# A change to a kernel

A Trainium2 kernel in Tile. Each change is traced through the code before it is run; then its result is given, and at the end why.

## The inputs

From the reference program:

~~~python
D_MODEL = 1024
BATCH = 1
SEQ = 1024
DEPTH = 1
HEAD_DIM = 64
N_ATTN_HEADS = 8
N_GMLP_GROUPS = 8
D_ATTN = N_ATTN_HEADS * HEAD_DIM
D_GMLP = N_GMLP_GROUPS * HEAD_DIM
D_MIX = D_ATTN + D_GMLP
D_IN = 3 * D_ATTN + 2 * D_GMLP
DILATIONS = ((128, 1), (512, 4), (2048, 16))
ROPE_THETA = 500000.0
ROPE_DIM = HEAD_DIM // 4
CHUNK = 128
D_FF = 2816
CONV_WIDTH = 3
D_PLE = 256
LN_EPS = 1e-5
ALPHA = (2.0 * DEPTH) ** 0.25
BETA = (8.0 * DEPTH) ** -0.25
NEG_INF = -1e30
kernel_name = "hybrid_dilated_attn_gmlp_deepnorm_layer"
_first_inputs = setup_inputs
_narrow_inputs = setup_inputs
~~~

The reference program's inputs, by name, type and shape:

~~~text
x: float32 [1, 1024, 1024]
p: float32 [1, 1, 1024, 256]
positions: int32 [1, 1024]
w_in: float32 [1, 1024, 2560]
ln_z_g: float32 [1, 512]
ln_z_b: float32 [1, 512]
w_s: float32 [1, 8, 128, 128]
b_s: float32 [1, 8, 128]
w_o: float32 [1, 1024, 1024]
ln1_g: float32 [1, 1024]
ln1_b: float32 [1, 1024]
w_ff_a: float32 [1, 1024, 2816]
w_ff_b: float32 [1, 1024, 2816]
conv_w: float32 [1, 3, 2816]
conv_b: float32 [1, 2816]
w_ff_down: float32 [1, 2816, 1024]
ln2_g: float32 [1, 1024]
ln2_b: float32 [1, 1024]
w_ple_gate: float32 [1, 1024, 1024]
b_ple_gate: float32 [1, 1024]
w_ple_in: float32 [1, 256, 1024]
ln3_g: float32 [1, 1024]
ln3_b: float32 [1, 1024]
~~~

## The kernel

This version passes the check below. Parts that the changes do not touch are left out, as marked.

~~~python
import collections
import math
from contextlib import ExitStack
import concourse.bass as bass
import concourse.tile as tile
from concourse import mybir
from concourse._compat import with_exitstack
import concourse._compat as _compat
def _warn_once_fixed(msg, *args, **kwargs):
    kwargs.pop("level", None)
    pass
_compat.warn_once_per_call_stack = _warn_once_fixed
# ... lines 13 to 22 left out
OP = mybir.AluOpType
PSUM = bass.MemoryType.PSUM
DRAM = bass.MemoryType.DRAM
S = 1024
DM = 1024
NT = S // 128
KB = DM // 128
H = 8
# ... lines 31 to 36 left out
EPS = 1e-5
# ... lines 38 to 45 left out
def hybrid_layer(ctx, tc, x, xT, pT, pos, w_in, ln_z_g, ln_z_b, w_sT, b_sT, w_o,
# ... lines 47 to 49 left out
    PE, ACT, DVE, POOL, SP = nc.tensor, nc.scalar, nc.vector, nc.gpsimd, nc.sync
    ctx.enter_context(tc.manual_schedule())
    consts = ctx.enter_context(tc.tile_pool(name="consts", bufs=1))
    pool = ctx.enter_context(tc.tile_pool(name="pool", bufs=1))
    small = ctx.enter_context(tc.tile_pool(name="small", bufs=2))
    dram = ctx.enter_context(tc.tile_pool(name="dram", bufs=1, space=DRAM))
    def big(shape, dt, name):
        return pool.tile(shape, dt, name=name, tag="L", bufs=3)
    def page(shape, dt, name):
        return pool.tile(shape, dt, name=name, tag="pg", bufs=24)
    def wpage(shape, dt, name):
        return pool.tile(shape, dt, name=name, tag="w", bufs=12)
    def rawpage(shape):
        return pool.tile(shape, F32, name="raw", tag="raw", bufs=2)
# ... lines 64 to 73 left out
    def ps1(tag):
        if tag == "T":
            tag = ("D1", "B", "B")[n_t[0] % 3]
            n_t[0] += 1
        if tag == "P":
            return psL[0].tile([128, 512], F32, name=tag, tag=tag, bufs=4)
        if tag in ("S", "O"):
            return psL[0].tile([128, 512], F32, name=tag, tag=tag, bufs=2)
        return psR.tile([128, 512], F32, name=tag, tag=tag, bufs=2 if tag == "B" else 1)
    def psA(name):
        return psL[0].tile([128, 1024], F32, name=name, tag="A", bufs=2)
    def psB(name):
        return ps1("B")
    def psD(name):
        n_d[0] += 1
        return ps1(f"D{(n_d[0] + 1) % 2}")
    def copy(eng, dst, src):
        if eng is ACT:
            ACT.activation(dst, src, AF.Copy)
        else:
            eng.tensor_copy(dst, src)
    def split(hi, lo, src, hi_eng=ACT, lo_eng=DVE):
        copy(hi_eng, hi, src)
        lo_eng.tensor_tensor(lo, src, hi.bitcast(F32), OP.subtract)
    def load_w(src, shape, name, hi_eng=ACT, lo_eng=POOL, parts=1, alloc=wpage):
        raw = rawpage(shape)
        hi = alloc(shape, F32R, name + "h")
        lo = alloc(shape, F32R, name + "l")
        n = shape[1] // parts
        for q in range(parts):
            SP.dma_start(raw[:, q * n:(q + 1) * n], src[:, q * n:(q + 1) * n])
        for q in range(parts):
            sl = slice(q * n, (q + 1) * n)
            split(hi[:, sl], lo[:, sl], raw[:, sl], hi_eng, lo_eng)
        return hi, lo
    def mm3(ps, sh, sl, mh, ml, first, last, chain=False):
        PE.matmul(ps, sh, mh, start=first, stop=False, skip_group_check=chain)
        PE.matmul(ps, sh, ml, start=False, stop=False, skip_group_check=chain)
        PE.matmul(ps, sl, mh, start=False, stop=last, skip_group_check=chain)
    def bcast(dst, vec, n, eng=SP):
        eng.dma_start(dst, bass.AP(tensor=vec.tensor, offset=vec.offset, ap=[[0, 128], [1, n]]))
        return dst
    ctx.callback(close_psum)
    psum_left("psA1")
    ident = consts.tile([128, 128], F32, name="ident")
    mask = consts.tile([128, S], F32, name="mask")
    bs = consts.tile([128, H], F32, name="bs")
    warm = wpage([128, 512], mybir.dt.bfloat16, "warm")
    DVE.memset(warm, 0.0)
    neg = consts.tile([128, 5], F32, name="neg")
    negone, neghalf = neg[:, 0:4], neg[:, 4:5]
    POOL.memset(negone, -1.0)
    POOL.memset(neghalf, -0.5)
    cos_t = consts.tile([128, NT, 8], F32, name="cos_t")
    sin_t = consts.tile([128, NT, 8], F32, name="sin_t")
    def ln_stats(src, n, eps=EPS):
        nch = n // 512
        st = small.tile([128, 2, 6], F32, name="st", bufs=2)
        for c in range(nch):
            DVE.bn_stats(st[:, c, :], src[:, c * 512:(c + 1) * 512])
        return ln_rs(st[:, 0:nch, :], eps)
    def ln_rs(st, eps):
        mv = small.tile([128, 2], F32, name="mv", bufs=3)
        DVE.bn_aggr(mv, st)
        rs = small.tile([128, 1], F32, name="rs", bufs=3)
        DVE.tensor_scalar(rs, mv[:, 1:2], eps, None, op0=OP.add)
        POOL.tensor_tensor(rs, rs, neghalf, OP.pow)
        return mv, rs
    def ln_dve(dst, src, mv, rs, g_bc, b_bc):
        DVE.scalar_tensor_tensor(dst, src, mv[:, 0:1], g_bc, op0=OP.subtract, op1=OP.mult)
        DVE.scalar_tensor_tensor(dst, dst, rs[:, 0:1], b_bc, op0=OP.mult, op1=OP.add)
    def ln_act_pool(dst, src, mv, rs, g_bc, b_bc):
        nb = small.tile([128, 1], F32, name="nb", bufs=2)
        DVE.scalar_tensor_tensor(nb, mv[:, 0:1], -1.0, rs, op0=OP.mult, op1=OP.mult)
        ACT.activation(dst, src, AF.Identity, bias=nb[:, 0:1], scale=rs[:, 0:1])
        POOL.tensor_tensor(dst, dst, g_bc, OP.mult)
# ... lines 150 to 169 stand in the diff
            self.done = []
        def load(self, n=1):
            for _ in range(n):
                self.done.append(load_w(self.srcs[len(self.done)], self.shape, self.name, lo_eng=self.lo_eng))
        def __getitem__(self, k):
# ... lines 175 to 233 stand in the diff
            ml = W[k // 2][1][:, k % 2, :]
            for t in range(2):
                i = 2 * j + t
                mm3(pa[:, t * 512:(t + 1) * 512], xs(xh, k, i), xs(xl, k, i), mh, ml, k == 0, k == KB - 1)
            yield
# ... lines 239 to 245 stand in the diff
            psv = ps.rearrange("p (c d) -> p c d", c=4)
            cs, gs = slice(4 * ch, 4 * ch + 4), slice(g * 64, (g + 1) * 64)
            mm3(psv, wsh[:, g, :], wsl[:, g, :], znh[:, cs, gs], znl[:, cs, gs], True, True)
            uv = u[:, cs, gs]
            DVE.scalar_tensor_tensor(uv, psv, bs[:, g:g + 1], uv, op0=OP.add, op1=OP.mult)
            yield
    gms = {}
    def gm_T(i):
        gt = psB("gt")
        for k in range(4):
            PE.transpose(gt[:, k * 128:(k + 1) * 128], u[:, i, k * 128:(k + 1) * 128], ident)
        gm = page([128, 2, 512], F32R, "gm")
        split(gm[:, 0, :], gm[:, 1, :], gt)
        gms[i] = gm
    def wo_mm(ps, a, hf, WO):
        cs = slice(hf * 512, (hf + 1) * 512)
        for k in range(4):
# ... lines 263 to 270 stand in the diff
                next(g)
                next(gg)
                next(gg)
                if n % 2:
                    WOL.load(1)
            run(gg)
            next(g)
            next(g)
            WOL.load(1)
            gm_T(0)
            next(g)
            gm_T(1)
        run(g)
        if j == 0:
            wsr = rawpage([128, H, 128])
            SP.dma_start(wsr, w_sT)
            POOL.affine_select(wsr, wsr, pattern=[[0, H], [1, 128]], compare_op=OP.is_ge, fill=0.0,
                               base=0, channel_multiplier=-1)
            wsh = wpage([128, H, 128], F32R, "wsh")
            wsl = wpage([128, H, 128], F32R, "wsl")
# ... lines 291 to 304 stand in the diff
            xsl = xr[:, hf * 512:(hf + 1) * 512]
# ... lines 306 to 317 stand in the diff
            SP.dma_start(posi, pos)
            bcast(inv, c_inv, 8)
# ... lines 320 to 326 stand in the diff
    DVE.tensor_tensor(ang, posf[:, :, None].to_broadcast([128, NT, 8]),
                      inv[:, None, :].to_broadcast([128, NT, 8]), OP.mult)
    for sc in (1024.0, 1.0):
        DVE.tensor_scalar(nn, ang, 1.0 / (2.0 * math.pi * sc), MAGIC, op0=OP.mult, op1=OP.add)
        DVE.tensor_scalar(nn, nn, -MAGIC, None, op0=OP.add)
        for cc in TWO_PI:
            DVE.scalar_tensor_tensor(ang, nn, -cc * sc, ang, op0=OP.mult, op1=OP.add)
    DVE.tensor_scalar(ang, ang, PI_CLAMP, -PI_CLAMP, op0=OP.min, op1=OP.max)
    ACT.activation(sin_t, ang, AF.Sin)
    DVE.tensor_scalar(nn, ang, -1.0, None, op0=OP.mult)
    DVE.tensor_tensor(nn, nn, ang, OP.max)
    DVE.tensor_scalar(nn, nn, -1.0, math.pi / 2, op0=OP.mult, op1=OP.add)
    ACT.activation(cos_t, nn, AF.Sin)
    KE = big([128, 4, S], F32R, "KE")
    KO = big([128, 4, S], F32R, "KO")
    VL = big([128, 4, H, 128], F32R, "VL")
    VP = {}
    def vs(kb):
        if kb < 4:
            return VL[:, kb]
# ... lines 347 to 364 stand in the diff
        sb = sin_t[:, 2 * j:2 * j + 2, None, :].to_broadcast([128, 2, H, 8])
        r = page([128, 4, 2, H, 8], F32, "rt")
        x1 = tv[:, :, :, 0:8]
        x2 = tv[:, :, :, 8:16]
        POOL.tensor_tensor(r[:, 0], x1, cb, OP.mult)
        POOL.tensor_tensor(r[:, 1], x2, sb, OP.mult)
        POOL.tensor_tensor(r[:, 2], x2, cb, OP.mult)
        POOL.tensor_tensor(r[:, 3], x1, sb, OP.mult)
        POOL.tensor_tensor(x1, r[:, 0], r[:, 1], OP.subtract)
        POOL.tensor_tensor(x2, r[:, 2], r[:, 3], OP.add)
    def tok_T(tok, t, tag="B"):
        kt = ps1(tag)
        for k in range(4):
            PE.transpose(kt[:, k * 128:(k + 1) * 128], tok[:, t, k * 128:(k + 1) * 128], ident)
        return kt.rearrange("p (a b) -> p a b", a=4)
    def k_post(j, tok, t):
        kt = tok_T(tok, t)
        ts = slice((2 * j + t) * 128, (2 * j + t + 1) * 128)
        copy(ACT, KE[0:64, :, ts], kt[0:64])
        copy(ACT, KO[64:128, :, ts], kt[64:128])
        DVE.tensor_tensor(KE[64:128, :, ts], kt[0:64], KE[0:64, :, ts].bitcast(F32), OP.subtract)
        DVE.tensor_tensor(KO[0:64, :, ts], kt[64:128], KO[64:128, :, ts].bitcast(F32), OP.subtract)
    QE, QO, QLE, QLO = {}, {}, {}, {}
    q_lows = []
    def zero_q_lows():
        e, o = page([128, 4, 256], F32R, "qle"), page([128, 4, 256], F32R, "qlo")
        POOL.memset(e[64:128].bitcast(F32), 0.0)
        POOL.memset(o[0:64].bitcast(F32), 0.0)
        q_lows.append((e, o))
    def q_post(j, t):
        tok = q_toks[j]
        if t == 0:
# ... lines 397 to 400 left out
            QLE[j], QLO[j] = q_lows.pop()
        qe, qo, qle, qlo = QE[j], QO[j], QLE[j], QLO[j]
        kt = tok_T(tok, t, "T")
        ts = slice(t * 128, (t + 1) * 128)
        copy(ACT, qe[0:64, :, ts], kt[0:64])
        copy(ACT, qo[64:128, :, ts], kt[64:128])
        copy(ACT, qo[0:64, :, ts], kt[64:128])
        def rest():
            copy(DVE, qe[64:128, :, ts], kt[0:64])
            DVE.tensor_tensor(qle[0:64, :, ts], kt[0:64], qe[0:64, :, ts].bitcast(F32), OP.subtract)
            DVE.tensor_tensor(qlo[64:128, :, ts], kt[64:128], qo[64:128, :, ts].bitcast(F32), OP.subtract)
        return rest
    W = Wk
    Wq = group(0)
    post = None
    for j in range(4):
        pa = psA("kps")
        g = dense_pair(j, W, pa)
        if post is not None:
            for t in range(2):
                for _ in range(5 - 3 * t):
                    next(g)
                k_post(*post, t)
        run(g)
        if j == 1:
            Wq.load(2)
        if j == 3:
            Wq.load(2)
        tok = page([128, 2, 512], F32, "tok")
        ACT.activation(tok.rearrange("p a b -> p (a b)"), pa, AF.Copy)
        rope(tok, j)
        post = (j, tok)
    W = Wq
    q_toks = {}
    def q_dense(j):
        tok = page([128, 2, 512], F32, "tok")
        for t in range(2):
            ps = ps1("O") if j == 1 and t == 1 else ps1("D0")
            i = 2 * j + t
            for k in range(KB):
                mm3(ps, xs(xh, k, i), xs(xl, k, i), W[k // 2][0][:, k % 2, :], W[k // 2][1][:, k % 2, :],
                    k == 0, k == KB - 1)
                if k % 2 == 1 and k < KB - 1:
                    yield
            ACT.activation(tok[:, t, :], ps, AF.Copy, scale=0.125)
            yield
        rope(tok, j)
        q_toks[j] = tok
    pa = psA("qps")
    g = dense_pair(0, W, pa)
    for t in range(2):
        for _ in range(5 - 3 * t):
            next(g)
        k_post(*post, t)
    run(g)
    zero_q_lows()
    q_toks[0] = page([128, 2, 512], F32, "tok")
    ACT.activation(q_toks[0].rearrange("p a b -> p (a b)"), pa, AF.Copy, scale=0.125)
# ... lines 459 to 461 left out
    def load_wou():
        for k in range(4):
            raw = rawpage([128, DM])
            hi = wpage([128, DM], F32R, "wouh")
            lo = wpage([128, DM], F32R, "woul")
            WOU.append((hi, lo))
            SP.dma_start(raw, w_o[k])
            if k:
                yield
            for hf in range(2):
                cs = slice(hf * 512, (hf + 1) * 512)
                copy(ACT, hi[:, cs], raw[:, cs])
                yield
                POOL.tensor_tensor(lo[:, cs], raw[:, cs], hi[:, cs].bitcast(F32), OP.subtract)
            if k == 0:
                yield
# ... lines 478 to 480 left out
    def unit_PV(I, h, m, pt):
        st = unit_state[I, h]
        if m == 0:
            st["o"] = ps1("O")
        o = st["o"]
        if m == 0 and h % 2:
            rb = rbs.pop((I, h // 2))
            for part in range(2):
                PE.transpose(o[:, 256 + part * 128:384 + part * 128], rb[:, part, :], ident)
        for kb in (2 * m, 2 * m + 1):
            full = kb <= 2 * I
            src = (kb - 2 * m) * 256
            osl = o[:, 0:256] if full else o[:, 128:256]
            wd = 256 if full else 128
            v = vs(kb)[:, h, :]
            for hl in range(2):
                PE.matmul(osl, v, pt[:, hl, src:src + wd], start=kb == 0 and hl == 0,
                          stop=kb == 2 * I + 1 and hl == 1)
    def unit_out(I, h):
        st = unit_state.pop((I, h))
        o = st["o"]
        p, odd = divmod(h, 2)
# ... lines 503 to 513 left out
    def ln1_gen(i, quick):
        xr = x1[i]
        st = small.tile([128, 2, 6], F32, name="st", bufs=2)
# ... lines 517 to 539 left out
        ACT.activation(xr, xr, AF.Identity, bias=nb[:, 0:1], scale=rs[:, 0:1])
# ... lines 541 to 548 left out
    sides = []
# ... lines 550 to 556 left out
    def early_mix(I):
        mh, ml = mix_hl[I] = mix_pages()
# ... lines 559 to 561 left out
    def wo_up(I):
# ... lines 563 to 566 left out
        mh, ml = mix_hl.pop(I, None) or mix_pages()
        for t in range(2):
            xr = x1[2 * I + t] = page([128, DM], F32, "x1")
# ... lines 570 to 576 left out
        for t in range(2):
            xr = x1[2 * I + t]
# ... lines 579 to 600 left out
    def unit_S(I, h, chunk):
        part, c0, w_, last, off = chunk
        st = unit_state.setdefault((I, h), {})
        n = (2 * I + part + 1) * 128
        p, odd = divmod(h, 2)
# ... lines 606 to 609 left out
        if part == 0 and c0 == 0:
# ... lines 611 to 613 left out
            st["nmx"] = small.tile([128, 4], F32, name="nmx", bufs=5)
# ... lines 615 to 632 left out
        dst = st[part][:, c0:c0 + w_]
# ... lines 634 to 637 left out
    def unit_exp(I, h, part):
        st = unit_state[I, h]
        ACT.activation(st[part], st[part], AF.Exp, bias=st["m", part], scale=-1.0,
                       accum_out=st["den"][:, part, h % 2:h % 2 + 1])
# ... lines 642 to 645 left out
    def unit_T(I, h, m):
        st = unit_state[I, h]
# ... lines 648 to 653 left out
        for n, (part, kb) in enumerate(blocks):
# ... lines 655 to 667 left out
        for _ in range(k):
# ... lines 669 to 731 left out
    class XOp:
        def __init__(self, alloc):
            self.hl = alloc()
        def dst(self, hl, j):
# ... lines 736 to 750 left out
    def t_pair(eng, j):
        e, o = x1[2 * j], x1[2 * j + 1]
        t = tc12[j] = page([128, DM], F32, "tc12")
        eng.tensor_tensor(t[:, 0:512], o[:, 0:512], e[:, 0:512], OP.subtract)
        eng.tensor_tensor(t[:, 512:1024], o[:, 512:1024], t[:, 0:512], OP.subtract)
    def t_pair2(eng, j):
        o = x1[2 * j + 1]
        eng.tensor_tensor(o[:, 0:512], o[:, 512:1024], o[:, 0:512], OP.subtract)
    def t_pair3(eng, j):
        e = x1[2 * j]
        eng.tensor_tensor(e[:, 512:1024], e[:, 512:1024], tc12[j][:, 512:1024], OP.subtract)
    def op_src(op, j):
        if op == "B11":
            return x1[2 * j][:, 0:512]
        if op in ("B21", "T4"):
# ... lines 766 to 770 left out
        return tc12[j][:, 0:512] if op == "T1" else tc12[j][:, 512:1024]
    def op_T(op, j, tag="B", defer=False):
        if op not in xops:
            xops[op] = XOp(op_alloc[op])
        ps = ps1(tag)
        src = op_src(op, j)
        for k in range(4):
            PE.transpose(ps[:, k * 128:(k + 1) * 128], src[:, k * 128:(k + 1) * 128], ident)
        pv = ps.rearrange("p (a b) -> p a b", a=4)
        his, los = xops[op].dst(0, j), xops[op].dst(1, j)
        for hi, sl in his:
            copy(ACT, hi, pv[:, sl])
        def sub():
            for (hi, sl), (lo, _) in zip(his, los):
                DVE.tensor_tensor(lo, pv[:, sl], hi.bitcast(F32), OP.subtract)
        if defer:
            later.append(sub)
        else:
            sub()
    def xt_gen():
        for j in range(2):
            for op in ("B11", "B21"):
                op_T(op, j, tag="S", defer=True)
                yield "stop"
# ... lines 795 to 797 left out
    for _ in range(3):
        next(g1_)
    rest = q_post(0, 0)
    next(g1_)
    rest()
    rest = q_post(0, 1)
    next(g1_)
    rest()
    next(g1_)
    queue.extend([g1_, q_dense(2), q_dense(3)])
    wou = load_wou()
    for _ in range(3):
        next(wou)
    def at_12():
        pump(20)
        sides.append(wou)
    def at_17():
        while next(wou, "end") != "end":
            pass
        rate[0] = 2
        queue.append(wo_up(0))
    def at_20():
        queue.append(wo_up(1))
    def at_25():
        rate[0] = 1
        queue.append(wo_up(2))
    raws = {}
    def load_raw(w, g, e):
        src = w_a if w == 0 else w_b
        r = rawpage([128, DM]) if e == 0 else wpage([128, DM], F32, "wraw")
        SP.dma_start(r, src[2 * g + e])
        raws[w, e] = r
    def early_raw():
        for w in range(2):
            load_raw(w, 0, 0)
    def at_30():
# ... lines 834 to 843 stand in the diff
    cw = mask[:, 0:NF * 4].rearrange("p (f c) -> p f c", c=4)
    SP.dma_start(cw, conv)
    SEQ = ("A11", "A12", "S1", "S2", "S3", "S4", "A22")
    XOPS = ("B11", "B21", "T1", "T2", "T3", "B22", "T4")
    wops, s24 = {}, {}
    LO, HI = slice(0, 512), slice(512, 1024)
    def prep_s(w, eng):
        r0, r1 = raws[w, 0], raws[w, 1]
# ... lines 852 to 857 stand in the diff
        g, r = divmod(q, 14)
        p, w = divmod(r, 2)
# ... lines 860 to 872 stand in the diff
        split(t[:, 0].rearrange("p a b -> p (a b)"), t[:, 1].rearrange("p a b -> p (a b)"), src[0][:, src[1]],
              ACT, eng)
        wops[q] = t
        if op == "S3" and g + 1 < NG:
            load_raw(w, g + 1, 0)
        if op == "A22" and g + 1 < NG:
            load_raw(w, g + 1, 1)
    banks, ctile, tt = {}, {}, {}
    CHAIN = "XYZXXZX"
    DCHAIN = "XYXZXZX"
    OUT = ((0, 0), (0, 0), (1, 1), (0, 1), (1, 1), (0, 1), (1, 0))
    def eo(t, e):
        return t.rearrange("p (j e c) -> p e j c", e=2, c=128)[:, e]
    def blk(t):
        return t.rearrange("p (j c) -> p j c", c=128)
    def product(q, cs=slice(0, 512)):
        g, r = divmod(q, 14)
        p, w = divmod(r, 2)
        c = CHAIN[p]
        if p < 3 and cs.start == 0:
            banks[c, w] = ps1("P" if c == "X" or c == "Z" and g == 0 else "B" if c == "Y" and g else ("D0", "D1")[w])
        bank = banks[c, w]
        t, x = wops[q], xops[XOPS[p]]
        if cs.stop == 512:
            del wops[q]
        for k in range(4):
            mm3(bank[:, cs], t[:, 0, k, :], t[:, 1, k, :], x.mov(0, k)[:, cs], x.mov(1, k)[:, cs],
                k == 0 and p < 3 and cs.start == 0, k == 3, True)
    def evac(q):
# ... lines 902 to 908 left out
        dst = eo(ctile[g, w, e], o)
        bank = blk(banks[CHAIN[p], w])
        if p in (0, 2, 3, 6):
            copy(ACT, dst, bank)
        else:
            DVE.tensor_tensor(dst, dst, bank, OP.add)
    def conv1(g, e):
        f = 2 * g + e
        c = ctile.pop((g, 0, e))
        t = tt[g, e] = page([128, S], F32, "ht")
        ACT.activation(t, c, AF.Identity, bias=cw[:, f, 3:4], scale=cw[:, f, 2:3])
        DVE.scalar_tensor_tensor(t[:, 1:S], c[:, 0:S - 1], cw[:, f, 1:2], t[:, 1:S], op0=OP.mult, op1=OP.add)
        DVE.scalar_tensor_tensor(t[:, 2:S], c[:, 0:S - 2], cw[:, f, 0:1], t[:, 2:S], op0=OP.mult, op1=OP.add)
    def conv2(g, e):
        ACT.activation(tt[g, e], tt[g, e], AF.Gelu)
    def conv3(g, e):
        POOL.tensor_tensor(tt[g, e], tt[g, e], ctile[g, 1, e], OP.mult)
    def hid_out(g):
        t0, t1 = tt.pop((g, 0)), tt.pop((g, 1))
        c0, c1 = ctile.pop((g, 1, 0)), ctile.pop((g, 1, 1))
        DVE.tensor_tensor(blk(c0[:, LO]), eo(t0, 0), eo(t0, 1), OP.subtract)
        DVE.tensor_tensor(blk(c0[:, HI]), eo(t1, 1), blk(c0[:, LO]), OP.subtract)
        DVE.tensor_tensor(blk(c1[:, LO]), eo(t1, 0), blk(c0[:, HI]), OP.subtract)
        DVE.tensor_tensor(blk(c1[:, HI]), eo(t0, 1), eo(t1, 1), OP.add)
        hv = hid_d[g].rearrange("p o (j c) -> p o j c", c=128)
        SP.dma_start(hv[:, 0], eo(t0, 0))
        SP.dma_start(hv[:, 1], eo(t1, 0))
        SP.dma_start(hv[:, 2], eo(t1, 1))
        SP.dma_start(hid_d[g][:, 3:5, :], c0.rearrange("p (a b) -> p a b", a=2))
        SP.dma_start(hid_d[g][:, 5:7, :], c1.rearrange("p (a b) -> p a b", a=2))
    HIDX = {"A11": 0, "A12": 1, "A22": 2, "S3": 3, "S2": 4, "S4": 5, "S1": 6}
    n = 0
    for r in wo_up(3):
        n += 1
        if n in (1, 3):
            op_T("T1", n // 2)
        if n in (4, 5, 6, 7):
# ... lines 946 to 971 stand in the diff
    def load_wd0(q):
        wd0.append(big([128, 4, DM], F32, "wd0"))
        for g in range(4 * q, min(4 * q + 4, NG)):
            SP.dma_start(wd0[q][:, g % 4, LO], w_down[2 * g, :, LO])
    def load_wd1(n):
        for g in range(len(wd1), min(len(wd1) + n, NG)):
            wd1.append(page([128, DM], F32, "wd1"))
            SP.dma_start(wd1[g][:, LO], w_down[2 * g + 1, :, LO])
    def load_wd_rest(n):
        for _ in range(min(n, len(rest))):
            g = rest.pop(0)
            SP.dma_start(wd0[g // 4][:, g % 4, HI], w_down[2 * g, :, HI])
            SP.dma_start(wd1[g][:, HI], w_down[2 * g + 1, :, HI])
    rest = list(range(NG))
    def load_x1(n):
        for i in order[len(x1r):len(x1r) + n]:
            x1r.append(i)
            x1[i] = page([128, DM], F32, "x1r")
            SP.dma_start(x1[i], x1_d[i])
# ... lines 991 to 993 left out
    def fetch():
        if not starts:
            return
        p, g = starts.pop(0)
        m = min(2, NG - g)
        r = rawpage([128, 2, 512])
        SP.dma_start(r[:, 0:m, :], hid_d[g:g + m].rearrange("g p o n -> p g o n")[:, :, HIDX[DSEQ[p]], :])
        for c in range(m):
            araw[p * NG + g + c] = r
    def add_down(n):
        for first, f in ((12, 0), (18, 1), (23, 2), (29, 3)):
# ... lines 1005 to 1008 left out
            b11, b12, b21, b22 = w0[:, LO], w0[:, HI], wd1[g][:, LO], wd1[g][:, HI]
            if f == 0:
                DVE.tensor_tensor(b12, b22, b12, OP.subtract)
            elif f == 1:
                DVE.tensor_tensor(b11, b12, b11, OP.add)
            elif f == 2:
                DVE.tensor_tensor(b21, b21, b11, OP.subtract)
            else:
                DVE.tensor_tensor(b11, b22, b11, OP.subtract)
    def prep_down(n):
# ... lines 1019 to 1021 left out
        ra = araw.pop(n)[:, g % 2, :]
        A = aops[n] = wpage([128, 2, 512], F32R, "aop")
        split(A[:, 0], A[:, 1], ra)
# ... lines 1025 to 1027 left out
        if p in (0, 2, 3):
            src = w0[:, LO]
        elif p == 4:
            src = w0[:, HI]
        else:
            src = wd1[g][:, HI if p == 5 else LO]
        B = bops[n] = wpage([128, 2, 512], F32R, "bop")
        split(B[:, 0], B[:, 1], src)
    swap = {2: lambda: load_wd0(0), 3: lambda: (fetch(), fetch()), 4: lambda: load_wd0(1),
            6: lambda: load_wd0(2), 9: lambda: load_wd1(2), 11: lambda: prep_down(0), 12: lambda: load_wd1(2),
            13: lambda: prep_down(1)}
    first = {0: "T2 0", 1: "T2 1", 2: "T2 2", 3: "T2 3", 4: "T3 0", 5: "T3 1 T3 2", 6: "T3 3 B22 0",
             7: "B22 1 B22 2", 8: "B22 3 T4 0", 9: "T4 1 T4 2", 10: "T4 3"}
    todo = collections.defaultdict(list)
    LOOK = 5
# ... lines 1043 to 1049 stand in the diff
            t_pair2(POOL, q + 1)
        if 4 <= q < 8:
            t_pair3(POOL, q - 4)
        a = first.get(q, "").split()
        for op, j in zip(a[::2], a[1::2]):
            op_T(op, int(j))
        for f, *a in todo.pop(q, ()):
            f(*a)
        if q + LOOK >= 6:
            prep(q + LOOK)
        if q % 14 == 0:
            g = q // 14
            for d, f, e in ((12, conv1, 0), (13, conv2, 0), (14, conv3, 0), (14, conv1, 1), (15, conv2, 1),
                            (16, conv3, 1), (18, hid_out, None)):
                todo[q + d].append((f, g) if e is None else (f, g, e))
# ... lines 1065 to 1068 left out
    def evac_down(e, hf, j, bank):
        d = x1[2 * j + e][:, HI if hf else LO]
        if (e, hf, j) in touched:
            DVE.tensor_tensor(d, d, bank, OP.add)
        else:
            touched.add((e, hf, j))
            DVE.scalar_tensor_tensor(d, d, ALPHA, bank, op0=OP.mult, op1=OP.add)
    def drain(k):
        for _ in range(min(k, len(evq))):
            evac_down(*evq.pop(0))
    def down_product(p, hook=None):
        c = DCHAIN[p]
        if p in (0, 1, 3):
            dbank[c] = [ps1(t) for t in (("P",) * 4 if p == 0 else ("B", "B", "D0", "D1"))]
        bank = dbank[c]
        for g in range(NG):
            n = p * NG + g
            A, B = aops.pop(n), bops.pop(n)
            for j in range(4):
                cs = slice(j * 128, (j + 1) * 128)
                mm3(bank[j], A[:, 0, cs], A[:, 1, cs], B[:, 0], B[:, 1], g == 0 and p in (0, 1, 3), g == NG - 1, True)
            if n == 0:
                evac(14 * NG - 1)
            for f, *a in todo.pop(14 * NG + n, ()):
# ... lines 1093 to 1105 left out
        evq.extend((*DEST[p], j, bank[j]) for j in range(4))
# ... lines 1107 to 1110 left out
    def load_gate(k):
        graw[k] = page([128, DM], F32, "graw")
        SP.dma_start(graw[k], w_gate[k])
    def split_gate(k):
        if wgh[k // 4] is None:
            wgh[k // 4] = big([128, 4, DM], F32R, "wgh")
        if k == 0:
            wgl0.append(big([128, 4, DM], F32R, "wgl0"))
        hi = wgh[k // 4][:, k % 4, :]
        lo = wgl0[0][:, k, :] if k < 4 else wpage([128, DM], F32R, "wgl")
        split(hi, lo, graw.pop(k))
        wg[k] = (hi, lo)
    plraw, pl = [], []
    def load_ple(k):
        plraw.append(page([128, DM], F32, "plraw"))
        SP.dma_start(plraw[-1], w_ple[k] if k < 2 else pT[k - 2])
    def split_ple():
        hi, lo = page([128, DM], F32R, "plh"), page([128, DM], F32R, "pll")
# ... lines 1129 to 1150 left out
    def gate(i, nxt, mid):
# ... lines 1152 to 1156 left out
        st = small.tile([128, 3, 6], F32, name="st3", bufs=1)
# ... lines 1158 to 1278 left out
~~~

## The check

Each version is built for the chip and then run in the instruction-level simulator with its race detector on. The run must end, and the outputs must be finite and agree with the reference within bounds. A version can fail by a data race, a semaphore race, a deadlock, NaN or inf, wrong values, a read of memory that it has not written, or a refusal by the build. The simulator fills memory that was never written with NaN and refuses most reads of bytes that still belong to an earlier tile. Tile gives a tile its slot at its first write; tiles of one tag take their slots in the order in which the code first writes them, while other ready work may be reordered; a deadlock over slots is found when the kernel is built. The race detector takes semaphore waits and drains, with what follows from them, as order. Queue order serves between TensorE's matmuls and transposes, except in the row-tile case below; on another engine it does not order a compute instruction's write after an earlier compute instruction's read, whatever the distance. It also counts as data races, when nothing orders them, two engines on one PSUM bank and 32-partition quadrant, reads included; two matmuls from different row tiles of one tiling mode into one bank and quadrant; and two Pool instructions in which different Q7 cores both read or both write the same 16 partitions, the cores being counted from each operand's start partition. A wait on an engine's compute instruction covers its earlier compute instructions. Most reads of SBUF or PSUM bytes last written under another tensor's name are refused, padding included.

## Change 1, to the kernel above

~~~diff
--- before.py
+++ after.py
@@ -150,20 +150,15 @@
         POOL.tensor_tensor(dst, dst, b_bc, OP.add)
     x1acc_d = dram.tile([NT, 128, DM], F32, name="x1acc_d")
     x1_d = dram.tile([NT, 128, DM], F32, name="x1_d")
+    v_d = dram.tile([NT, 128, H, 128], F32R, name="v_d")
     hid_d = dram.tile([NG, 128, 7, 512], F32, name="hid_d")
-    xh = [[None] * 4 for _ in range(2)]
-    xl = [[None] * 4 for _ in range(2)]
-    def load_x(kh, tp, parts=1):
-        raw = page([128, 4, 256], F32, "xraw")
-        xh[kh][tp] = page([128, 4, 256], F32R, "xh")
-        xl[kh][tp] = page([128, 4, 256], F32R, "xl")
-        st = 4 // parts
-        for k in range(0, 4, st):
-            SP.dma_start(raw[:, k:k + st, :], xT[kh, tp, :, k:k + st, :])
-        for k in range(0, 4, st):
-            split(xh[kh][tp][:, k:k + st, :], xl[kh][tp][:, k:k + st, :], raw[:, k:k + st, :])
-    def xs(a, k, i):
-        return a[k // 4][i // 2][:, k % 4, (i % 2) * 128:(i % 2 + 1) * 128]
+    xh, xl = 0, 1
+    X = [[None] * NT for _ in range(2)]
+    def put_x(kh, i, src):
+        X[kh][i] = page([128, 2, 4, 128], F32R, "xhl")
+        split(X[kh][i][:, 0], X[kh][i][:, 1], src)
+    def xs(hl, k, i):
+        return X[k // 4][i][:, hl, k % 4, :]
     class Loader:
         def __init__(self, srcs, shape, name, lo_eng=POOL):
             self.srcs, self.shape, self.name, self.lo_eng = srcs, shape, name, lo_eng
@@ -175,59 +170,203 @@
             return self.done[k]
     def group(g, lo_eng=DVE):
         return Loader([w_in[g, s] for s in range(4)], [128, 2, 512], "wi", lo_eng)
-    W = []
-    W.append(load_w(w_in[4, 0], [128, 2, 512], "wi", lo_eng=DVE, parts=2))
-    load_x(0, 0, 4)
-    W.append(load_w(w_in[4, 1], [128, 2, 512], "wi", lo_eng=DVE, parts=2))
-    load_x(0, 1)
-    load_x(0, 2)
-    load_x(0, 3)
-    W.append(load_w(w_in[4, 2], [128, 2, 512], "wi"))
+    u = big([128, NT, 512], F32, "u")
+    xraw, wraw, wst = {}, {}, {}
+    def stage_x(kh, tp):
+        if tp in (1, 2):
+            n = 4 * (tp - 1) + 2 * kh
+            r = u[:, n:n + 2, :].rearrange("p a b -> p (a b)").rearrange("p (k c) -> p k c", c=256)
+        else:
+            r = page([128, 4, 256], F32, "xraw") if tp else rawpage([128, 4, 256])
+        xraw[kh, tp] = r
+        return r
+    def load_x(kh, tp):
+        SP.dma_start(stage_x(kh, tp), xT[kh, tp])
+    def raw_x(kh, tp, odd):
+        return xraw[kh, tp][:, :, odd * 128:(odd + 1) * 128]
+    def load_wraw(blk, s, parts=1):
+        r = wraw[blk, s] = wpage([128, 2, 512], F32, "wraw")
+        SP.dma_start(r, w_in[4 if blk in ("11", "21") else 3, s + (2 if blk[0] == "2" else 0)])
+    def split_wraw(p, blk, s):
+        hi, lo = wst[p, s] = wpage([128, 2, 512], F32R, "wih"), wpage([128, 2, 512], F32R, "wil")
+        split(hi, lo, wraw[blk, s])
+    r0, x0 = wpage([128, 2, 512], F32, "wraw"), stage_x(0, 0)
+    wraw["11", 0] = r0
+    SP.dma_start(r0[:, 0:1], w_in[4, 0][:, 0:1])
+    SP.dma_start(x0[:, 0:1], xT[0, 0, :, 0:1, :])
+    SP.dma_start(r0[:, 1:2], w_in[4, 0][:, 1:2])
+    for k in range(1, 4):
+        SP.dma_start(x0[:, k:k + 1], xT[0, 0, :, k:k + 1, :])
+    load_wraw("11", 1)
+    for tp in range(1, 4):
+        load_x(0, tp)
+    load_wraw("21", 0)
     load_x(1, 0)
     load_x(1, 1)
-    W.append(load_w(w_in[4, 3], [128, 2, 512], "wi"))
+    load_wraw("21", 1)
     load_x(1, 2)
     load_x(1, 3)
+    SP.dma_start(ident, c_id)
+    SP.dma_start(bs, b_sT)
+    SP.dma_start(mask, c_mask)
+    X[0][0] = page([128, 2, 4, 128], F32R, "xhl")
+    wst[0, 0] = wpage([128, 2, 512], F32R, "wih"), wpage([128, 2, 512], F32R, "wil")
+    def first_w(k):
+        split(wst[0, 0][0][:, k:k + 1], wst[0, 0][1][:, k:k + 1], r0[:, k:k + 1])
+    def first_x(k):
+        split(X[0][0][:, 0, k:k + 1], X[0][0][:, 1, k:k + 1], raw_x(0, 0, 0)[:, k:k + 1])
+    first_w(0)
+    first_x(0)
+    first_w(1)
+    for k in range(1, 4):
+        first_x(k)
+    split_wraw(0, "11", 1)
+    for tp in range(1, 4):
+        put_x(0, 2 * tp, raw_x(0, tp, 0))
+    zt = [psA("zA"), psA("zA")]
+    for _ in range(10):
+        PE.matmul(zt[0][:, 0:512], warm[:, 0:128], warm, start=True, stop=True)
+    zbank = {"X": [zt[0][:, 0:512], zt[0][:, 512:1024], zt[1][:, 0:512], zt[1][:, 512:1024]]}
+    ZCHAIN = "XYZXXZX"
+    ZOUT = ((0, 0), (0, 0), (1, 1), (0, 1), (1, 1), (0, 1), (1, 0))
+    sop = {}
+    def xop_of(p, j):
+        if p == 2 or p == 3:
+            return sop[p][:, j]
+        if p == 4 or p == 5:
+            return sop[p, j]
+        return X[0 if p == 0 else 1][2 * j + (p == 6)]
+    def zu_mm(p, s, kk, j):
+        k = 2 * s + kk
+        a = xop_of(p, j)
+        hi, lo = wst[p, s]
+        mm3(zbank[ZCHAIN[p]][j], a[:, 0, k, :], a[:, 1, k, :], hi[:, kk], lo[:, kk],
+            k == 0 and p < 3, k == 3, True)
+    zp = {}
+    def zu_evac(p, j):
+        e, hf = ZOUT[p]
+        if p == 0:
+            zp[j] = page([128, 2, 512], F32, "z")
+        bank = zbank[ZCHAIN[p]][j]
+        dst = u[:, 2 * j + e, :] if hf else zp[j][:, e, :]
+        if p == 6:
+            ACT.activation(dst, bank, AF.Gelu)
+        elif p in (0, 2, 3):
+            copy(ACT, dst, bank)
+        else:
+            DVE.tensor_tensor(dst, dst, bank, OP.add)
+    def zu_product(p):
+        if p in (1, 2):
+            zbank["YZ"[p - 1]] = [ps1(t) for t in ("B", "B", "D0", "D1")]
+        if p == 0:
+            for j in range(4):
+                for k in range(4):
+                    zu_mm(p, k // 2, k % 2, j)
+        else:
+            for k in range(4):
+                for j in range(4):
+                    zu_mm(p, k // 2, k % 2, j)
+    def s_sum(n, tp):
+        a11, a21, a12, a22 = raw_x(0, tp, 0), raw_x(0, tp, 1), raw_x(1, tp, 0), raw_x(1, tp, 1)
+        if n == 1:
+            DVE.tensor_tensor(a21, a21, a22, OP.add)
+        elif n == 2:
+            DVE.tensor_tensor(a11, a21, a11, OP.subtract)
+        elif n == 3:
+            DVE.tensor_tensor(a22, a22, a11, OP.subtract)
+        else:
+            DVE.tensor_tensor(a12, a12, a11, OP.subtract)
+    def s_split(n, tp):
+        src = {1: (0, 1), 2: (0, 0), 3: (1, 1), 4: (1, 0)}[n]
+        if n < 3:
+            if n + 1 not in sop:
+                sop[n + 1] = big([128, 4, 2, 4, 128], F32R, "zs")
+            d = sop[n + 1][:, tp]
+        else:
+            d = sop[n + 1, tp] = page([128, 2, 4, 128], F32R, "zs")
+        split(d[:, 0], d[:, 1], raw_x(src[0], tp, src[1]))
+    zu_product(0)
+    split_wraw(1, "21", 0)
+    for tp in range(4):
+        put_x(1, 2 * tp, raw_x(1, tp, 0))
+    split_wraw(1, "21", 1)
+    zu_product(1)
+    for s_ in range(2):
+        load_wraw("12", s_)
+    for s_ in range(2):
+        load_wraw("22", s_)
+    for j in range(4):
+        zu_evac(0, j)
+    for tp in range(4):
+        s_sum(1, tp)
+        s_split(1, tp)
+    for s_ in range(2):
+        DVE.tensor_tensor(wraw["11", s_], wraw["12", s_], wraw["11", s_], OP.subtract)
+        split_wraw(2, "11", s_)
+        if s_ == 0:
+            for j in range(4):
+                zu_evac(1, j)
+    zu_product(2)
+    for tp in range(4):
+        s_sum(2, tp)
+        s_split(2, tp)
+    for s_ in range(2):
+        DVE.tensor_tensor(wraw["11", s_], wraw["22", s_], wraw["11", s_], OP.subtract)
+        split_wraw(3, "11", s_)
+    for j in range(4):
+        zu_evac(2, j)
+    zu_product(3)
+    for j in range(4):
+        ACT.activation(zp[j][:, 0, :], zp[j][:, 0, :], AF.Gelu)
+    for tp in range(4):
+        put_x(1, 2 * tp + 1, raw_x(1, tp, 1))
+        s_sum(3, tp)
+        s_split(3, tp)
+    for s_ in range(2):
+        DVE.tensor_tensor(wraw["12", s_], wraw["22", s_], wraw["12", s_], OP.subtract)
+        split_wraw(4, "12", s_)
+    for j in range(4):
+        zu_evac(3, j)
+    zu_product(4)
+    for tp in (3, 0, 1, 2):
+        s_sum(4, tp)
+        s_split(4, tp)
+    for s_ in range(2):
+        split_wraw(5, "22", s_)
+        DVE.tensor_tensor(wraw["21", s_], wraw["21", s_], wraw["11", s_], OP.subtract)
+    for j in range(4):
+        zu_evac(4, j)
+    zu_product(5)
     gbz = page([128, 2, 512], F32, "gbz")
     bcast(gbz[:, 0, :], ln_z_g, 512)
     bcast(gbz[:, 1, :], ln_z_b, 512)
-    SP.dma_start(ident, c_id)
-    SP.dma_start(bs, b_sT)
-    SP.dma_start(mask, c_mask)
-    Wu = group(3, POOL)
-    Wu.load(4)
-    zt = [psA("zA"), psA("zA")]
-    for _ in range(10):
-        PE.matmul(zt[0][:, 0:512], warm[:, 0:128], warm, start=True, stop=True)
-    zbanks = [zt[0][:, 0:512], zt[0][:, 512:1024], zt[1][:, 0:512], zt[1][:, 512:1024],
-              psB("zB"), psB("zB2"), psD("zD"), psD("zD2")]
-    for kh in range(2):
-        for tp in range(4):
-            for k in range(4 * kh, 4 * kh + 4):
-                mh = W[k // 2][0][:, k % 2, :]
-                ml = W[k // 2][1][:, k % 2, :]
-                for i in (2 * tp, 2 * tp + 1):
-                    mm3(zbanks[i], xs(xh, k, i), xs(xl, k, i), mh, ml, k == 0, k == KB - 1)
-    W = Wu
+    for s_ in range(2):
+        split_wraw(6, "21", s_)
+    for j in range(4):
+        ACT.activation(u[:, 2 * j + 1, :], u[:, 2 * j + 1, :], AF.Gelu)
     znh = big([128, NT, 512], F32R, "znh")
     znl = big([128, NT, 512], F32R, "znl")
-    z_prev = []
-    def z_norm(i, zz, stats):
-        ln_dve(zz, zz, *stats, gbz[:, 0, :], gbz[:, 1, :])
+    def z_norm(i):
+        zz = zp[i // 2][:, i % 2, :]
+        ln_dve(zz, zz, *ln_stats(zz, 512), gbz[:, 0, :], gbz[:, 1, :])
         split(znh[:, i, :], znl[:, i, :], zz)
+    for j in range(4):
+        zu_evac(5, j)
+    zu_product(6)
     for tp in range(4):
-        z = page([128, 2, 512], F32, "z")
-        if tp < 2:
-            ACT.activation(z.rearrange("p a b -> p (a b)"), zt[tp], AF.Gelu)
-        else:
-            for t in range(2):
-                ACT.activation(z[:, t, :], zbanks[2 * tp + t], AF.Gelu)
-        for t in range(2):
-            stats = ln_stats(z[:, t, :], 512)
-            if z_prev:
-                z_norm(*z_prev.pop())
-            z_prev.append((2 * tp + t, z[:, t, :], stats))
-    z_norm(*z_prev.pop())
+        r = rawpage([128, 4, 128])
+        SP.dma_start(r, xT[0, tp, :, :, 128:256])
+        put_x(0, 2 * tp + 1, r)
+    Wv = group(2)
+    for j in range(4):
+        ACT.activation(u[:, 2 * j, :], u[:, 2 * j, :], AF.Gelu)
+    Wv.load(3)
+    z_norm(0)
+    z_norm(2)
+    for j in range(4):
+        zu_evac(6, j)
+    Wv.load(1)
+    W = Wv
     def dense_pair(j, W, pa):
         for k in range(KB):
             mh = W[k // 2][0][:, k % 2, :]
@@ -239,7 +378,6 @@
     def run(gen):
         for _ in gen:
             pass
-    u = big([128, NT, 512], F32, "u")
     def gmlp(ch):
         for g in range(H):
             ps = (psB if g % 2 else psD)("gps")[:, 0:256]
@@ -263,8 +401,23 @@
             mm3(ps, a(0, k), a(1, k), WO[k][0][:, cs], WO[k][1][:, cs], k == 0, k == 3)
     WOL = Loader([w_o[4 + k] for k in range(4)], [128, 1024], "wol", DVE)
     for j in range(4):
-        pa = psA("ups")
+        pa = psA("vps")
         g = dense_pair(j, W, pa)
+        if j == 0:
+            next(g)
+            z_norm(1)
+            next(g)
+            z_norm(3)
+        if j == 1:
+            next(g)
+            z_norm(4)
+            next(g)
+            z_norm(6)
+        if j == 2:
+            next(g)
+            z_norm(5)
+            next(g)
+            z_norm(7)
         if j == 3:
             gg = gmlp(0)
             for n in range(4):
@@ -291,14 +444,23 @@
             split(wsh, wsl, wsr)
         if j == 1:
             WOL.load(1)
-        ACT.activation(u[:, 2 * j:2 * j + 2, :].rearrange("p a b -> p (a b)"), pa, AF.Gelu)
-    Wv = group(2)
-    Wv.load(1)
+        for t in range(2):
+            v = page([128, H, 128], F32R, "vt")
+            split(v[:, :, 0:64], v[:, :, 64:128], pa[:, t * 512:(t + 1) * 512].rearrange("p (h d) -> p h d", h=H))
+            ACT.dma_start(v_d[2 * j + t], v)
+    Wk = group(1)
+    Wk.load(1)
     xrs = {}
+    def load_xr(i):
+        xrs[i] = page([128, DM], F32, "xr")
+        SP.dma_start(xrs[i], x[i * 128:(i + 1) * 128, :])
     def wo_low(i):
         gm = gms.pop(i)
-        xr = page([128, DM], F32, "xr")
-        ACT.dma_start(xr, x[i * 128:(i + 1) * 128, :])
+        if i == 0:
+            load_xr(0)
+        if i + 1 < NT:
+            load_xr(i + 1)
+        xr = xrs[i]
         for hf in range(2):
             ps = psD("wops")
             wo_mm(ps, lambda hl, k: gm[:, hl, k * 128:(k + 1) * 128], hf, WOL)
@@ -306,12 +468,11 @@
             DVE.scalar_tensor_tensor(xsl, xsl, ALPHA, ps, op0=OP.mult, op1=OP.add)
         if i > 0:
             ACT.dma_start(x1acc_d[i - 1], xrs.pop(i - 1))
-        xrs[i] = xr
     for i in range(NT):
         if i == 1:
             run(gmlp(1))
         if i == 2:
-            Wv.load(1)
+            Wk.load(1)
         if i == 6:
             rp = page([128, 5, NT, 8], F32, "rp")
             posi, inv = rp[:, 3, 0, :].bitcast(I32), rp[:, 4, 0, :]
@@ -320,7 +481,7 @@
         wo_low(i)
         if i + 2 < NT:
             gm_T(i + 2)
-    Wv.load(2)
+    Wk.load(2)
     ACT.dma_start(x1acc_d[NT - 1], xrs.pop(NT - 1))
     posf, ang, nn = rp[:, 0, 0, :], rp[:, 1], rp[:, 2]
     DVE.tensor_copy(posf, posi)
@@ -347,18 +508,8 @@
         if kb not in VP:
             VP[kb] = page([128, H, 128], F32R, "VP")
         return VP[kb]
-    W = Wv
-    Wk = group(1)
-    for j in range(4):
-        pa = psA("vps")
-        run(dense_pair(j, W, pa))
-        if j == 1:
-            Wk.load(2)
-        if j == 3:
-            Wk.load(2)
-        for t in range(2):
-            v = vs(2 * j + t)
-            split(v[:, :, 0:64], v[:, :, 64:128], pa[:, t * 512:(t + 1) * 512].rearrange("p (h d) -> p h d", h=H))
+    for kb in range(NT):
+        SP.dma_start(vs(kb), v_d[kb])
     def rope(tok, j):
         tv = tok.rearrange("p a (h d) -> p a h d", h=H)
         cb = cos_t[:, 2 * j:2 * j + 2, None, :].to_broadcast([128, 2, H, 8])
@@ -834,10 +985,14 @@
         queue.append(xt_gen())
         t_pair(POOL, 0)
         t_pair2(POOL, 0)
+    def pair_1():
+        yield
+        t_pair(POOL, 1)
+        yield
+        t_pair2(POOL, 1)
     def at_31():
         early_mix(3)
-        t_pair(POOL, 1)
-        t_pair2(POOL, 1)
+        sides.append(pair_1())
     attention({12: at_12, 17: at_17, 20: at_20, 25: at_25,
                29: early_raw, 30: at_30, 31: at_31})
     pump(100)
@@ -852,6 +1007,10 @@
         t = s24[w]
         eng.tensor_tensor(r0[:, LO], r0[:, LO], r1[:, LO], OP.subtract)
         eng.tensor_tensor(t[:, LO], r1[:, HI], r0[:, LO], OP.subtract)
+    def s1_sum(w):
+        r1 = raws[w, 1]
+        t = s24[w] = page([128, DM], F32, "s24")
+        DVE.tensor_tensor(t[:, HI], r1[:, LO], r1[:, HI], OP.add)
     def prep(q, alloc=None, eng=POOL):
         if q >= NG * 14:
             return
@@ -860,13 +1019,15 @@
         op = SEQ[p]
         alloc = alloc or wpage
         r0, r1 = raws[w, 0], raws.get((w, 1))
-        if op == "S1":
-            t = s24[w] = page([128, DM], F32, "s24")
-            DVE.tensor_tensor(t[:, HI], r1[:, LO], r1[:, HI], OP.add)
+        if op == "S1" and g:
+            s1_sum(w)
         if op == "S2":
-            prep_s(w, DVE)
+            sums = DVE if g else POOL
+            prep_s(w, sums)
             t = s24[w]
-            DVE.tensor_tensor(t[:, HI], r0[:, HI], t[:, LO], OP.subtract)
+            sums.tensor_tensor(t[:, HI], r0[:, HI], t[:, LO], OP.subtract)
+            if g == 0:
+                eng = DVE
         src = {"A11": (r0, LO), "A12": (r0, HI), "S2": (s24.get(w), LO), "S3": (r0, LO), "A22": (r1, HI),
                "S1": (s24.get(w), HI), "S4": (s24.get(w), HI)}[op]
         t = alloc([128, 2, 4, 128], F32R, "wop")
@@ -946,26 +1107,25 @@
             prep(n - 4, page, POOL if n > 5 else DVE)
         if n in (7, 9):
             load_raw(n // 9, 0, 1)
-        if n == 9:
+        if n == 8:
             t_pair(DVE, 2)
-        if n in (8, 10):
-            op_T("B11" if n == 8 else "B21", 2)
-        if n in (11, 12):
-            prep(n - 7, page, DVE)
-        if n == 13:
-            op_T("T1", 2)
+        if n in (8, 9, 10):
+            op_T(("B11", "B21", "T1")[n - 8], 2)
+        if n in (16, 17):
+            op_T(("B11", "B21")[n - 16], 3)
         advance()
     psum_left("psP")
-    for q in range(6):
+    for q in range(4):
         product(q, slice(0, 256))
         if q == 0:
-            op_T("B11", 3)
             while sides:
                 advance()
             t_pair(DVE, 3)
-        if q == 1:
-            op_T("B21", 3)
     op_T("T1", 3)
+    for w in range(2):
+        s1_sum(w)
+    for w in range(2):
+        prep(4 + w, page, DVE)
     DSEQ = ("A11", "A12", "S2", "S1", "S3", "S4", "A22")
     wd0, wd1 = [], []
     aops, bops, araw = {}, {}, {}
@@ -1043,7 +1203,7 @@
     for q in range(NG * 14):
         if q >= 14 * (NG - 1) and q % 14 in swap:
             swap[q % 14]()
-        product(q, slice(256, 512) if q < 6 else slice(0, 512))
+        product(q, slice(256, 512) if q < 4 else slice(0, 512))
         if q > 0:
             evac(q - 1)
         if q in (1, 2):
~~~

### Trace

1. The diff, in order.
   - Hunk 1: adds `v_d` (DRAM, F32R) and replaces the xh/xl pages with `X`, 16 pages of [128,2,4,128].
   - Hunk 2: `u` moves forward and doubles as x staging. The z and u projections become seven products (tags w, pg, raw, L; banks A, B, D0, D1).
   - Hunks 3 to 5: the old `u` goes; the j loop becomes V, with z_norm calls inside, and V is sent to `v_d`.
   - Hunks 6 to 8: Wk replaces Wv, xr loads are prefetched, and V is reloaded from `v_d` into VL and VP.
   - Later hunks: `pair_1`, `s1_sum`, op_T and prep moved; six split products become four.

2. Algebra of the seven products. `s_sum` leaves a21+a22 (S1) in a21, then S1−a11 (S2) in a11, then a22−S2 = a11−a21 (S3) in a22, then a12−S2 (S4) in a12. Weights are 11, 21, 12−11 (T1), 22−T1 (T2), 22−12 (T3), 22, and 21−T2. With `XYZXXZX`, X holds P0, then P0+S2T2, then that plus S3T3, then that plus A22(21−T2). Y holds a12·B21. Z holds S1T1, then plus S4·B22.
   `ZOUT` gives z even = P0+Y, u odd = S1T1+X after p4, u even = X after p3 plus Z after p5, z odd = X after p6. These are the four correct blocks, provided that every raw operand survives until its read.

3. PSUM. `psA` takes four banks, and B, B, D0, D1 the other four. Product 2 needs Y's four slots; `zu_evac(1, j)` stands before `zu_product(2)`, so the slots can be released. Accumulating again into X and Z passes `k == 0 and p < 3`, false for p 3 to 6, so `has_written` stays set. The first V tile needs zt[0], last read in `zu_evac(6, j)`, which is issued earlier. No wait cycle here.

4. Tag w, 12 slots: warm, four wraw and four wst make 9. wst[1,0] makes 11, and wst[1,1] takes the last slot plus warm's, warm being last read by the ten warm matmuls. The wraw for 12 and 22 take the four slots of wst[0,*], freed by product 0. Each later wst pair waits only for the preceding product, already issued on PE. At `Wv.load(3)` wst[6] holds 4 and Wv needs 6, then 2 more: 12. Closed.

5. Tag pg, 24 slots: xraw(·,3) 2, X even 8, zp 4, X[1] odd 4, sop[4] 4 makes 22. In the order `for tp in (3, 0, 1, 2)`, sop[5,3] makes 23; both xraw pages then end, leaving 21; three more make 24. gbz then takes a slot of sop[4] after product 4. Finally X 16, zp 4, gbz 1 is 21, with 3 left for `vt`. No cycle.
   Tag raw: (0,0) and (1,0) fill both slots until `s_split(4, 0)`; the next rawpage is the xT reload, later in the code. Tag L: u, sop[2], sop[3]; then znh and znl follow products 2 and 3. Closed.

6. Does staging in `u` outlive its readers? `n = 4 * (tp - 1) + 2 * kh` puts (0,1) at u[0:2], (1,1) at u[2:4], (0,2) at u[4:6], (1,2) at u[6:8]. Flat index k*256+c puts k=2,3 in the odd row of each pair. `zu_evac(2, j)` has e=1, hf=1, so it writes u rows 1, 3, 5, 7, in code before `put_x(1, 2 * tp + 1, raw_x(1, tp, 1))`.
   For tp=1 that read takes k=2,3 of a22 from u[3], which now holds S1·T1 for j=1. `s_sum(3, 1)` also reads a11's k=2,3 from u[1], overwritten as well. `zu_evac(3, j)` then writes the even rows before `s_sum(4, tp)` reads them. Tile's dependencies follow code order, so the wrong bytes are read on every schedule: finite, but not x. X[1][3] and X[1][5] also feed V, K and Q. If the kernel runs, its values are wrong. They are written under u's own name, so no foreign-bytes refusal arises.

7. The V round trip. `v_d = dram.tile([NT, 128, H, 128], F32R, name="v_d")`; page `vt` is F32R. The store is `ACT.dma_start(v_d[2 * j + t], v)` and the load `SP.dma_start(vs(kb), v_d[kb])`, where `VL` and `VP` are F32R too. Are these legal on ACT and SP, given that both sides name the same dtype?
   The Trainium skill's DMA page (the table of features tied to one generator) states that a float32r source is read as float32, so a float32r destination always casts. It gives casting DMAs to SWDGE, issued from GpSimd only, and says that this is enforced at build time. ACT and SP are HWDGE issuers. Every other printed DMA lands in F32: `raw`, `wraw`, `r`, `hid_d`, `x1_d`, `xr`; the F32R tiles there are filled by `split`. So nothing in the passing code shows an F32R destination to be allowed. Both new DMAs have one, and neither views it as F32. The suspicion stands: the store is refused while the instruction is being built.

8. Order of the round trip, in case it were accepted: `v_d[kb]` is written on ACT and read on SP; Tile tracks the DRAM tile's write and read, and emits the wait. VL takes an L slot after u, znh or znl ends; `gmlp(1)` and the wo_low work stand before. No race is seen.

9. xr prefetch: `load_xr(0)` at i=0, then i+1 each trip; `xrs.pop(i - 1)` stores the one finished. Each xr is written by DMA before its `scalar_tensor_tensor`. Closed.

10. Tail. `s1_sum(w)` reads raws[w,1], loaded by `load_raw(n // 9, 0, 1)` at n=7 and 9. For g=0, `prep(4 + w, page, DVE)` follows `s1_sum`, and `if op == "S1" and g` skips a second sum. `prep(q + LOOK)` starts at 6, so S2 follows. `range(4)` matches `q < 4`, giving products 4 and 5 their full width with start at column 0 only for p<3. `t_pair(DVE, 3)` precedes `op_T("T1", 3)`. op_T("B11", 3) moves to n=16 and needs x1[6], which wo_up(3) makes; where that yields lies in omitted lines, so it is left open.

11. Weighing. Two faults stand: the overwritten staging of step 6, certain once the kernel runs, and the F32R-destination DMAs on ACT and SP of step 7. The build comes before any run, so the DMA refusal is met first, as the Trainium skill states the rule. Should the builder treat equal F32R dtypes as a plain copy, wrong values would follow instead. The forecast is a refusal by the build.

Verdict before the run: the build refuses it (chance of passing: 3 in 100).

### Result

The version was refused by the build.

~~~text
ValueError: only gpsimd can initiate dmas that cast (dtypes that differ, or float32r to float32r), but attempted to cast in_=AP(tensor=Tile(name='vt_839', shape=VecI64([128, 8, 128]), dtype=dt.float32r, base_partition=0, manual_sbuf_range=None, manual_base_name=None, donated_from=None), offset=0, ap=[[1024, 128], [128, 8], [1, 128]], const_val=None, runtime_checks=(), dep_tracking_offset=None) to out=AP(tensor=Tile(name='v_d_86', shape=VecI64([8, 128, 8, 128]), dtype=dt.float32r, base_partition=0, manual_sbuf_range=None, manual_base_name=None, donated_from=None), offset=0, ap=[[1024, 128], [128, 8], [1, 128]], const_val=None, runtime_checks=(), dep_tracking_offset=None)
  line 1436, in kernel: hybrid_layer(tc, **args)
  line 450, in hybrid_layer: ACT.dma_start(v_d[2 * j + t], v)
~~~

## Trying a fix

Step 7 found this: `vt_839` to `v_d_86` is float32r to float32r on ACT, and the SP load repeats it; F32 views cure both. Step 6's fault stands behind it: tp 1 and 2 must finish `s_split(4, tp)` before `zu_evac(2, j)` writes `u`.

~~~diff
--- before.py
+++ after.py
@@ -151,5 +151,5 @@
     x1acc_d = dram.tile([NT, 128, DM], F32, name="x1acc_d")
     x1_d = dram.tile([NT, 128, DM], F32, name="x1_d")
-    v_d = dram.tile([NT, 128, H, 128], F32R, name="v_d")
+    v_d = dram.tile([NT, 128, H, 128], F32, name="v_d")
     hid_d = dram.tile([NG, 128, 7, 512], F32, name="hid_d")
     xh, xl = 0, 1
@@ -314,6 +314,4 @@
         DVE.tensor_tensor(wraw["11", s_], wraw["22", s_], wraw["11", s_], OP.subtract)
         split_wraw(3, "11", s_)
-    for j in range(4):
-        zu_evac(2, j)
     zu_product(3)
     for j in range(4):
@@ -326,8 +324,13 @@
         DVE.tensor_tensor(wraw["12", s_], wraw["22", s_], wraw["12", s_], OP.subtract)
         split_wraw(4, "12", s_)
+    for tp in (1, 2):
+        s_sum(4, tp)
+        s_split(4, tp)
+    for j in range(4):
+        zu_evac(2, j)
     for j in range(4):
         zu_evac(3, j)
     zu_product(4)
-    for tp in (3, 0, 1, 2):
+    for tp in (3, 0):
         s_sum(4, tp)
         s_split(4, tp)
@@ -448,5 +451,5 @@
             v = page([128, H, 128], F32R, "vt")
             split(v[:, :, 0:64], v[:, :, 64:128], pa[:, t * 512:(t + 1) * 512].rearrange("p (h d) -> p h d", h=H))
-            ACT.dma_start(v_d[2 * j + t], v)
+            ACT.dma_start(v_d[2 * j + t], v.bitcast(F32))
     Wk = group(1)
     Wk.load(1)
@@ -510,5 +513,5 @@
         return VP[kb]
     for kb in range(NT):
-        SP.dma_start(vs(kb), v_d[kb])
+        SP.dma_start(vs(kb).bitcast(F32), v_d[kb])
     def rope(tok, j):
         tv = tok.rearrange("p a (h d) -> p a h d", h=H)
~~~

Both DMAs become plain F32 copies with the same bits. Every staged read precedes the writes of `u`, and Z is still evacuated before product 5. Tag pg reaches 2+12+4+4+2=24; `sop[5, 3]` can then take the slot of xraw(0,3), last read in `s_sum(4, 3)`, issued earlier, so no cycle. Open risks are a check on F32R operands filled through an F32 view, and the tail, where n=16 and 17 depend on left-out yields. A pass is somewhat likelier than not. Chance of passing: 62 in 100.

The patched version passed the check.

The run confirms that the F32 views satisfy the build's cast rule and that the whole patch passes; the patched version was not run on a chip. The patch cures the fault for the check and keeps the V round trip and the staging in `u`. It gives up issuing `zu_evac(2, j)` before product 3. The reordering was never tested alone. Issuing both DMAs from gpsimd was another place to mend the refusal.

## Why change 1 failed

The rule comes from the build's message, and the Trainium skill's DMA page says the same: a float32r destination always casts, and a casting DMA may be issued only from GpSimd. Before the change V reached `vs(2 * j + t)` through `split`, with no DMA.

Behind it stands the rule for staging in a tile that is also a result: Tile keeps the code order of conflicting accesses to the same bytes, so every read of a staged operand must stand before the write that takes its bytes.

On a chip. The build refuses this version, so no program exists and nothing reaches a chip.

The trace in hindsight. Step 7 decided it, by the right cause. One sentence there is false: "Every other printed DMA lands in F32". `SP.dma_start(posi, pos)` lands in a view bitcast to I32; the conclusion about F32R stands. Step 1 places the start of the Wk load and of the xr prefetch in "Hunks 6 to 8"; `Wk = group(1)` and `load_xr` enter in hunk 5. Step 4's "Each later wst pair waits only for the preceding product" is too broad: by the count of 12, the pairs of products 5 and 6 can take slots of `wraw` pages whose last read has passed. Tag w still closes.

The result settles step 7's open doubt: equal float32r ends count as a cast. Step 6's second fault recounts correctly, though no run showed it alone; the patched version lacks it, since `zu_evac(2, j)` and `zu_evac(3, j)` follow `s_split(4, tp)` for tp 1 and 2. Step 10 left `x1[6]` open because of left-out lines; the patched version keeps those tail lines and passes.

To carry over. When a change stores or loads an F32R tile by DMA, check the issuing engine and both dtypes: dtypes that differ, and float32r to float32r, count as a cast, which only gpsimd may initiate. An F32 view of every float32r end makes it a plain copy.
